# A change to a kernel

A Trainium2 kernel in raw Bass. Each change is traced through the code before it is run; then its result is given, and at the end why.

## The inputs

From the reference program:

~~~python
D_MODEL = 2048
BATCH = 1
SEQ = 256
DEPTH = 2
N_A_LAYERS = DEPTH // 2
N_B_LAYERS = DEPTH - N_A_LAYERS
RMS_EPS = 1e-6
L2_EPS = 1e-6
NEG_INF = -1e30
FORCE_SCORE = 1e4
GDN_QK_HEADS = 16
GDN_V_HEADS = 32
GDN_HEAD_DIM = 128
GDN_QK_DIM = GDN_QK_HEADS * GDN_HEAD_DIM
GDN_V_DIM = GDN_V_HEADS * GDN_HEAD_DIM
GDN_CONV_DIM = 2 * GDN_QK_DIM + GDN_V_DIM
GDN_CONV = 4
GDN_CHUNK = 64
GDN_IN_DIM = GDN_CONV_DIM + GDN_V_DIM + 2 * GDN_V_HEADS
NSA_HEADS = 16
NSA_KV_GROUPS = 4
NSA_HEADS_PER_GROUP = NSA_HEADS // NSA_KV_GROUPS
NSA_HEAD_DIM = 128
NSA_Q_DIM = NSA_HEADS * NSA_HEAD_DIM
NSA_IN_DIM = NSA_Q_DIM + 3 * NSA_HEADS
NSA_KV_DIM = 6 * NSA_KV_GROUPS * NSA_HEAD_DIM
CMP_BLOCK = 32
CMP_STRIDE = 16
CMP_HIDDEN = 256
SEL_BLOCK = 64
SEL_COUNT = 16
WINDOW = 512
Q_BLOCK = 128
SEL_RATIO = SEL_BLOCK // CMP_STRIDE
SEL_OVERLAP_W = (1.0, 2.0, 2.0, 2.0, 1.0)
FFN_HIDDEN = -(-8 * D_MODEL // (3 * 256)) * 256
kernel_name = "yoco_gdn_nsa_hybrid"
~~~

The reference program's inputs, by name, type and shape:

~~~text
x: float32 [1, 256, 2048]
mixer_norm_g: float32 [2, 2048]
ffn_norm_g: float32 [2, 2048]
ffn_w_gate_up: float32 [2, 2048, 11264]
ffn_w_down: float32 [2, 5632, 2048]
gdn_w_in: float32 [1, 2048, 12352]
gdn_conv_w: float32 [1, 4, 8192]
gdn_a_log: float32 [1, 32]
gdn_dt_bias: float32 [1, 32]
gdn_out_norm_g: float32 [1, 128]
gdn_w_out: float32 [1, 4096, 2048]
kv_norm_g: float32 [2048]
kv_w: float32 [2048, 3072]
cmp_pos: float32 [32, 128]
cmp_w1_k: float32 [4096, 256]
cmp_w2_k: float32 [256, 128]
cmp_w1_v: float32 [4096, 256]
cmp_w2_v: float32 [256, 128]
nsa_w_in: float32 [1, 2048, 2096]
nsa_w_out: float32 [1, 2048, 2048]
final_norm_g: float32 [2048]
~~~

## The kernel

This version passes the check below. Parts that the changes do not touch are left out, as marked.

~~~python
import concourse.bass as bass
from concourse import mybir
from contextlib import ExitStack
P = 128
SEQ, DM = 256, 2048
NT = SEQ // P
KT = DM // P
COLS = 512
CHK = 4
CHUNK = CHK * COLS
PIECE = CHUNK // 2
WS = 4
# ... lines 13 to 16 left out
KVG = 4
CB = 15
CMPB = 32
# ... lines 20 to 31 left out
K_ID, K_TRI, K_ONE, K_CAP, K_STRT, K_M1, K_M1T, K_LV = [P * i for i in range(8)]
K_D1 = K_LV + MASKED * P
K_D0 = K_D1 + P
K_CD = K_D1 + 2 * P
K_CV = K_CD + NT * CB
K_SL = K_CV + NT * CB
K_EPS = K_SL + 16
K_NH = K_EPS + 1
K_END = K_NH + 8
A_CONV, A_GAIN = 0, GROUPS * 32
A_ALOG = A_GAIN + 5 * KT
A_DT = A_ALOG + HEADS
A_ONG = A_DT + HEADS
A_POS = A_ONG + 1
A_END = A_POS + CMPB
GW = 36
AW = 28
PREP, SOLVE, OUT, ONCE = "prep", "solve", "out", "once"
# ... lines 50 to 56 left out
    if it in (0, 1):
        return slots | {16 + 2 * n: ("z", n) for n in range(8)}
    return slots | {16 + n: ("out", n) for n in range(8)} | {24 + n: ("z", n) for n in range(8)}
# ... lines 60 to 71 stand in the diff
    (15, "fill", None, PREP), (15, "s", 0, SOLVE), (15, "silu_qk", None, PREP), (16, "ks", 1, SOLVE),
    (16, "squares", None, PREP), (17, "v1", 0, SOLVE), (17, "ss", 0, PREP), (18, "v_t", 1, PREP), (18, "o", 0, SOLVE),
    (19, "osum", None, SOLVE), (19, "factors", None, PREP), (19, "qkn", None, PREP), (20, "k_t", 0, PREP),
    (20, "oscale", None, SOLVE), (21, "gb", 0, PREP), (22, "conv_v0", None, PREP), (22, "decay", None, PREP),
    (23, "o_t", 1, SOLVE), (24, "beta", None, PREP), (24, "kkqk", 1, PREP), (25, "lt", 1, PREP),
    (26, "at", 0, PREP), (26, "init", None, PREP), (27, "conv_v1", None, PREP), (28, "silu_v", None, PREP),
    (29, "v_t2", 0, PREP)]
# ... lines 79 to 85 stand in the diff
    (15, "o_t", 0, ATT), (15, "q_t", 1, PROJ)]
ATT_STEPS.sort(key=lambda e: e[0])
def steps_at(table, hs, which):
    return [(n, p, w) for h, n, p, w in table if h == hs and w in which]
class Phase:
    def __init__(self, start, lists, lo=0, hi=0, body=()):
        self.start, self.lo, self.hi = dict(start), lo, hi
        self.per = {k: sum(q == k for q, _ in body) for k in start}
# ... lines 94 to 106 left out
    def before(self, name, it):
        key = it if isinstance(it, int) and it in self.base else "body"
        pair, at = self.index[key][name]
        value = self.base[key][pair] + at
        return value if key != "body" else (it - self.lo) * self.per[pair] + value
    def after(self, name, it):
        return self.before(name, it) + 1
def gdn_uses(it, which):
    uses, slots = [], gdn_slots(it)
    for hs in range(32):
        part, n = slots.get(hs, (None, 0))
        if part == "out" and n % 2:
            uses.append((f"a{gdn_acc(part, n)}", f"out{n // 2}"))
        if part not in (None, "out") and n == 7:
# ... lines 121 to 143 left out
CMP_USES = [("a0", "hid0"), ("a1", "hid1"), ("x0", "hid_t"), ("x1", "w2")]
ZERO = {"a0": 0, "a1": 0, "x0": 0, "x1": 0}
NORM0 = Phase(ZERO, {0: NORM_USES})
GDN = Phase(NORM0.end, {0: gdn_uses(0, (PREP, ONCE)), 1: gdn_uses(1, (PREP, SOLVE)),
# ... lines 148 to 152 left out
KV = Phase(NORM2.end, {0: KV_USES})
CMP = Phase(KV.end, {0: CMP_USES})
NORM3 = Phase(CMP.end, {0: NORM_USES})
ATTN = Phase(NORM3.end, {0: att_uses((PROJ, ONCE)), 1: att_uses((PROJ, ATT)), 4: att_uses((ATT, OUT)),
# ... lines 157 to 173 left out
def build(nc, stream, consts, params, tails, w2, gfin, x, out):
    f32, f32r = mybir.dt.float32, mybir.dt.float32r
    ALU, ACT, AX = mybir.AluOpType, mybir.ActivationFunctionType, mybir.AxisListType
    MUL, ADD, SUB = ALU.mult, ALU.add, ALU.subtract
    ds = bass.ds
    D_SC = float(P) ** -0.5
    ONE = dict(start=True, stop=True)
    ctx = ExitStack()
    def sb(name, shape, dt=f32):
# ... lines 183 to 187 left out
    with ctx:
        RAW = sb("RAW", [P, RAWS, CHUNK])
        W_HI, W_LO = (sb(n, [P, WS, PIECE], f32r) for n in ("W_HI", "W_LO"))
        X_HI, X_LO = (sb(n, [P, KT * SEQ], f32r) for n in ("X_HI", "X_LO"))
        A_HI, A_LO = (sb(n, [P, CHK * SEQ], f32r) for n in ("A_HI", "A_LO"))
        H = sb("H", [P, NT, DM])
        K, PRM = sb("K", [P, K_END]), sb("PRM", [P, A_END])
        GA, GP, CW, SM = sb("GA", [P, GROUPS * GW]), sb("GP", [P, GW]), sb("CW", [P, 32]), sb("SM", [P, 24])
        TR, UR, NR, YR, YC, YD = (sb(n, [P, 1024], f32r) for n in ("TR", "UR", "NR", "YR", "YC", "YD"))
        Y_OF = [YR] * MASKED + [YC, YD]
        WORK = sb("WORK", [P, 13 * 1024 + 384])
        ACC = [psum(f"ACC{i}") for i in range(2)]
        SIDE = [psum(f"SIDE{i}") for i in range(2)]
        def w(off, n):
            return WORK[:, off:off + n]
        def tiles2(ap):
            return ap.rearrange("p (t n) -> p t n", t=NT)
        def units(ap, n=P):
            return ap.rearrange("p (u n) -> p u n", n=n)
# ... lines 207 to 211 left out
        def every(at, n=8):
# ... lines 213 to 220 left out
        cq, cv, qkn, vb, E, ES, N, AT, UF, zs = [w(2064 + 1024 * i, 1024) for i in range(10)]
        S, kd = w(2064 + 10240, 512), w(2064 + 10752, 512)
# ... lines 223 to 227 left out
        vS = [w(2624, 1024), w(3648, 1024)]
        b0 = 4672
# ... lines 230 to 236 stand in the diff
        scc, scb, small = w(b0 + 8192, 120), w(b0 + 8320, 120), w(b0 + 8448, 64)
        gsig = w(b0 + 8512, 96)
        hn = tiles2(w(8 * 1024, NT * DM))
        gfs = w(2 * 1024, DM)
        (in_head, in_const, tail_in, w2_in, fin_in, pad_zero, hi_ready, lo_ready, w_used, x_hi, sumsq, rstd, tail_hi, tail_lo,
         gate_abs, gate_exp, gate_ea, gate_ln, gate_g, gate_cum, gate_fac, conv_done, silu_done, sq_done, rb_done,
         qkn_done, gp_ready, gbc_done, dif_done, exp_done, lt_hi, tu_fill, tu_ready, osq_done, osum_done,
         ors_done, o_scaled, act_hi, xp_done, xp_hi, xp_lo, mx_done, p_exp, sc_max, sc_exp, pc_ready,
         att_done, y_done, out_done, dve_chain, pool_chain) = (sem(n) for n in (
             "in_head in_const tail_in w2_in fin_in pad_zero hi_ready lo_ready w_used x_hi sumsq rstd tail_hi tail_lo "
# ... lines 247 to 253 left out
        side_full = [sem(f"side_full{i}") for i in range(2)]
        side_out = [sem(f"side_out{i}") for i in range(2)]
# ... lines 256 to 276 left out
        def products(pe, c, h, acc, hi, lo, first, last, base=0):
            pe.wait_ge(lo_ready, c + (h + 1))
            for q in range(2):
                for t in range(NT):
                    dst = ACC[acc][:, t * COLS:(t + 1) * COLS]
                    at = (base + 2 * (h % 2) + q) * SEQ + t * P
                    wh, wl = (b[:, h % WS, q * COLS:(q + 1) * COLS] for b in (W_HI, W_LO))
# ... lines 284 to 287 left out
        def turn(pairs, p):
            for to, src in pairs:
                m = nc.tensor.transpose(SIDE[p][:, to:to + P], src, ident)
            m.then_inc(side_full[p], 1)
        def by_block(buf):
            return [((b * NT + t) * P, buf[:, t * COLS + b * P:t * COLS + (b + 1) * P])
                    for b in range(4) for t in range(NT)]
        def by_unit(buf):
            return [((hl * NT + t) * P, buf[:, (t * 4 + hl) * P:(t * 4 + hl + 1) * P])
                    for t in range(NT) for hl in range(4)]
        def norm_tensor(pe, norm, r, ready):
            wait_past(pe, side_out[r % 2], norm.before(f"norm{r}", 0))
            if ready:
# ... lines 301 to 317 stand in the diff
                m = nc.tensor.matmul(SIDE[p][:, u * P:(u + 1) * P], lhs[:, at + u * P:at + (u + 1) * P],
                                     rhs[:, u * P:(u + 1) * P], **ONE)
            m.then_inc(side_full[p], 1)
        def gdn_step_tensor(pe, name, p, g, it):
            if p is None:
                return
            wait_past(pe, side_out[p], GDN.before(name, it))
# ... lines 325 to 331 stand in the diff
                for t in range(NT):
                    nc.tensor.matmul(dst[:, 32 * t:32 * t + 32], tri, gg[:, t, :], **ONE)
                nc.tensor.matmul(dst[:, 64:96], ones, gg[:, 0, :], **ONE).then_inc(side_full[0], 1)
            elif name == "qk_t":
                pe.wait_ge(acc_out[0], GDN.after("qk", it))
                turn(by_block(tokraw), p)
            elif name == "v_t":
                pe.wait_ge(acc_out[0], GDN.after("v", it))
                turn(by_block(tokraw), p)
            elif name == "ss":
# ... lines 342 to 344 left out
                m.then_inc(side_full[p], 1)
# ... lines 346 to 348 left out
            elif name == "gb":
# ... lines 350 to 352 left out
                m.then_inc(side_full[p], 1)
            elif name == "kkqk":
# ... lines 355 to 362 left out
                m.then_inc(side_full[p], 1)
# ... lines 364 to 367 left out
            elif name in ("lt", "at"):
                pe.wait_ge(side_out[1], GDN.after("kkqk", it))
                src = ES if name == "lt" else E
                turn([(u * P, src[:, u * P:(u + 1) * P]) for u in range(8)], p)
            elif kind == "y":
# ... lines 373 to 375 left out
                else:
                    pe.wait_ge(side_out[1], GDN.after(f"t{lv - 1}", it))
                unit_products(p, NR, TR)
            elif kind == "t":
                pe.wait_ge(side_out[0], GDN.after(f"y{lv}", it))
# ... lines 381 to 383 left out
            elif name == "nw":
                pe.wait_ge(side_out[1], GDN.after("t5", it))
                unit_products(p, N, TR[:, :].bitcast(f32))
            elif name == "ru":
                pe.wait_ge(side_out[1], GDN.after("nw", it))
                unit_products(p, YR, UR)
            elif name == "v0":
                pe.wait_ge(side_out[0], GDN.after("ru", it))
                unit_products(p, UF, vb, 4)
            elif name == "s":
                pe.wait_ge(side_out[1], GDN.after("v0", it))
                unit_products(p, kd, E, 4)
            elif name == "ks":
                pe.wait_ge(side_out[0], GDN.after("s", it))
# ... lines 398 to 402 left out
                m.then_inc(side_full[p], 1)
            elif name == "v1":
                pe.wait_ge(side_out[1], GDN.after("ks", it))
                unit_products(p, UF, vb[:, 512:1024], 4, 512)
            elif name == "o":
                pe.wait_ge(side_out[0], GDN.after("v1", it))
# ... lines 409 to 412 left out
        def gdn_tensor(pe, it):
            which, c, pieces = gdn_which(it), gdn_c(it), gdn_pieces(it)
            for hs in range(32):
                part, n, h = pieces.get(hs, (None, 0, 0))
                if part == "out":
                    acc, k = gdn_acc(part, n), n // 2
                    if n % 2 == 0:
                        pe.wait_ge(acc_out[acc], GDN.before(f"out{k}", it))
                        if k == 0:
                            pe.wait_ge(side_out[1], GDN.after("o_t", it - 1))
# ... lines 423 to 425 left out
                elif part:
                    acc, k = gdn_acc(part, n), n // 2
                    if n == 0:
                        wait_past(pe, acc_out[acc], GDN.before(part, it))
# ... lines 430 to 436 left out
        def ffn_tensor(pe, ph, base, norm, it, nxt):
# ... lines 438 to 440 left out
            for k in range(12):
                if k < 8 and not final_:
                    if k % 4 == 0:
                        pe.wait_ge(acc_out[k // 4], ph.before("up" if k else "gate", it))
# ... lines 445 to 448 left out
                if k >= 8 and not first:
                    pe.wait_ge(acc_out[k % 2], ph.before(f"down{k - 8}", it))
                    if k == 8:
                        pe.wait_ge(side_out[0], ph.before("hid_t", it) if not final_ else ph.end["x0"])
# ... lines 453 to 456 left out
            if not final_:
                pe.wait_ge(side_out[0], ph.before("hid_t", it))
# ... lines 459 to 462 left out
        def kv_tensor(pe):
            for s in range(6):
                acc = s % 2
                pe.wait_ge(acc_out[acc], KV.before(f"kv{s}", 0))
                for k in range(4):
                    if s == 0:
                        pe.wait_ge(side_out[k % 2], NORM2.after(f"norm{k}", 0))
                    for half in range(2):
                        products(pe, 2 * B_KV, 8 * s + 2 * k + half, acc, X_HI, X_LO, k == 0, k == 3, 4 * k)
                    if k == 0 and s - 1 in KV_TURNED:
                        pe.wait_ge(side_out[1 - acc], KV.before(f"kv_t{s - 1}", 0))
                        pe.wait_ge(acc_out[1 - acc], KV.after(f"kv{s - 1}", 0))
                        turn(by_block(tkv[1 - acc]), 1 - acc)
        def compress_tensor(pe):
            for kv in range(2):
                pe.wait_ge(xp_lo, kv + 1)
                pe.wait_ge(acc_out[kv], CMP.before(f"hid{kv}", 0))
                for k in range(8):
# ... lines 481 to 499 stand in the diff
            pe.wait_ge(w2_in, 16)
            for kt in range(2):
                nc.tensor.matmul(SIDE[1][:, 0:60], w2s[:, kt * P:(kt + 1) * P], hcT[:, kt * 64:kt * 64 + 60],
                                 start=kt == 0, stop=kt == 1)
            for gq in range(KVG):
                for kt in range(2):
                    at = (2 + kt) * 64 + gq * CB
                    m = nc.tensor.matmul(SIDE[1][0:CB, COLS + gq * P:COLS + (gq + 1) * P], hcT[:, at:at + CB],
                                         w2s[:, 256 + kt * P:256 + (kt + 1) * P], start=kt == 0, stop=kt == 1)
            m.then_inc(side_full[1], 1)
        def att_step_tensor(pe, name, p, g, it):
            wait_past(pe, side_out[p], ATTN.before(name, it))
# ... lines 512 to 518 stand in the diff
                for hl in range(4):
                    m = nc.tensor.matmul(dst[:, hl * SEQ:(hl + 1) * SEQ], qT[:, hl * SEQ + P:(hl + 1) * SEQ],
                                         kT[b][:, ds(g * SEQ, SEQ)], **ONE)
                m.then_inc(side_full[p], 1)
            elif name[:3] == "sc0":
                for hl in range(4):
                    m = nc.tensor.matmul(dst[:, hl * P:(hl + 1) * P], qT[:, hl * SEQ:hl * SEQ + P],
                                         kT[b][:, ds(g * SEQ, P)], **ONE)
                m.then_inc(side_full[p], 1)
# ... lines 528 to 533 left out
            elif name[:2] == "pv" and b >= 0:
                pe.wait_ge(side_out[0], ATTN.after(f"pt1{name[-1]}", it))
                pe.wait_ge(side_out[1], ATTN.after(f"pt0{name[-1]}", it))
# ... lines 537 to 543 left out
                m.then_inc(side_full[p], 1)
            elif name == "scc":
# ... lines 546 to 548 left out
                m.then_inc(side_full[p], 1)
            elif name == "ptc":
# ... lines 551 to 553 left out
                m.then_inc(side_full[p], 1)
            elif name == "pvc":
                pe.wait_ge(side_out[0], ATTN.after("ptc", it))
# ... lines 557 to 559 left out
                m.then_inc(side_full[p], 1)
# ... lines 561 to 563 left out
            elif name == "q_t":
                pe.wait_ge(acc_out[0], ATTN.after("q", it))
                turn(by_block(qtok), p)
        def att_tensor(pe, it):
            c, which = att_c(it), att_which(it)
            for hs in range(16):
                j, half = hs // 2, hs % 2
                if j < 4 and PROJ in which:
                    if hs == 0:
                        pe.wait_ge(acc_out[0], ATTN.before("q", it))
# ... lines 574 to 576 left out
                if j >= 4 and OUT in which:
                    acc = (j + 1) % 2
                    if half == 0:
                        pe.wait_ge(acc_out[acc], ATTN.before(f"out{j - 4}", it))
                        if j == 4:
                            pe.wait_ge(side_out[0], ATTN.before("sc1a", it) if ATT in which else ATTN.end["x0"])
# ... lines 583 to 589 left out
        def split_hi(act, c, h):
# ... lines 591 to 595 left out
            nc.scalar.activation(W_HI[:, h % WS, :], raw_piece(h), ACT.Copy).then_inc(hi_ready, 1)
        def take_out(act, p, n, dst, src=None, func=ACT.Copy, **more):
            act.wait_ge(side_full[p], n)
            nc.scalar.activation(dst, SIDE[p][:, :] if src is None else src, func, **more).then_inc(side_out[p], 1)
        def stripe_out(acc, dst, scale, func=ACT.Copy):
# ... lines 601 to 604 left out
        def norm_scalar(act, norm, nth, r, gain):
            act.wait_ge(side_full[r % 2], norm.after(f"norm{r}", 0))
            for q in range(4):
                kt = 4 * r + q
# ... lines 609 to 611 left out
        def squares(act, nth, ready, to):
# ... lines 613 to 615 left out
            for t in range(NT):
                if t:
                    act.wait_ge(sumsq, 2 * nth + 1)
                nc.scalar.activation(to[t], H[:, t, :], ACT.Square, accum_out=sumsq_c[:, t:t + 1]).then_inc(sumsq, 1)
        def act_in_scalar(act, p, n, used, gain=1.0):
# ... lines 621 to 633 stand in the diff
                nc.scalar.activation(spl, spl, ACT.Exp, scale=-1.0).then_inc(gate_exp, 1)
                act.wait_ge(gate_exp, 2)
                nc.scalar.activation(spl, spl, ACT.Ln, bias=1.0).then_inc(gate_ln, 1)
            elif name == "gates2":
# ... lines 638 to 640 left out
            elif name in ("qk_t", "v_t"):
                wait_past(act, conv_done, g * 4 + (2 if name == "v_t" else 0))
                take_out(act, p, n, cin[:, :, 3:3 + SEQ], SIDE[p][:, :].rearrange("p (b n) -> p b n", n=SEQ))
            elif name == "silu_qk":
                act.wait_ge(conv_done, g * 4 + 2)
                nc.scalar.activation(cq, cq, ACT.Silu).then_inc(silu_done, 1)
# ... lines 647 to 649 left out
            elif name == "silu_v":
                act.wait_ge(conv_done, g * 4 + 4)
                nc.scalar.activation(cv, cv, ACT.Silu).then_inc(silu_done, 1)
# ... lines 653 to 656 left out
            elif name == "fill":
                eye = [every(K_ID)[:, :, w_::2] for w_ in range(2)]
                nc.scalar.activation(units(TR[:, :])[:, :, 1::2], eye[1], ACT.Copy)
                nc.scalar.activation(units(UR[:, :])[:, :, 0::2], eye[0], ACT.Copy).then_inc(tu_fill, 1)
            elif name == "factors":
                act.wait_ge(gp_ready, g + 1)
                nc.scalar.activation(units(E), each(GP[:, 8:16]), ACT.Copy).then_inc(gbc_done, 1)
            elif name == "decay":
                act.wait_ge(dif_done, g + 1)
                nc.scalar.activation(E, E, ACT.Exp).then_inc(exp_done, 1)
            elif name == "lt":
                act.wait_ge(side_full[p], n)
                nc.scalar.activation(NR[:, :], SIDE[p][:, :], ACT.Copy).then_inc(lt_hi, 1)
            elif name == "at":
                take_out(act, p, n, AT)
            elif name == "y4":
                act.wait_ge(side_full[p], n)
# ... lines 674 to 686 left out
            elif name == "osum":
                act.wait_ge(side_out[0], GDN.after("o", it))
# ... lines 689 to 691 left out
        def gdn_scalar(act, it):
            which, c, pieces = gdn_which(it), gdn_c(it), gdn_pieces(it)
            a_free = c + max([h + 1 for part, n, h in pieces.values() if part == "out"] or [16])
            for hs in range(32):
                part, n, h = pieces.get(hs, (None, 0, 0))
# ... lines 697 to 714 left out
        def ffn_scalar(act, ph, base, it, nrm, nxt):
            c = ffn_c(base, it)
            first, final_ = (isinstance(it, int) and it == n for n in (0, FBLK))
            for k in range(12):
# ... lines 719 to 722 left out
                if k == 3:
                    act.wait_ge(w_used, c + 8)
                    act.wait_ge(acc_out[1], ph.before("up", it))
# ... lines 726 to 735 left out
        def kv_scalar(act):
            act.wait_ge(rstd, 3)
            for s in range(6):
                acc = s % 2
                for k in range(8):
                    split_hi(act, 2 * B_KV, 8 * s + k + WS)
                    if s == 5 and k == 4:
                        blocks_hi(act, 0)
                    if k == 2 and s - 1 in KV_TURNED:
# ... lines 745 to 765 stand in the diff
        def att_step_scalar(act, name, p, g, it, used):
# ... lines 767 to 772 stand in the diff
                                             scale=SM[:, 6 + t:7 + t])
                i.then_inc(side_out[0], 1)
            elif name[:2] == "sc" and b >= 0:
                t = int(name[2])
                sm, wd = (sm1, SEQ) if t else (sm0, P)
                act.wait_ge(mx_done, g * 4 + (2 * b + 2 - t))
                for hl in range(4):
                    part = sm[:, hl * wd:(hl + 1) * wd]
                    at = b * 8 + t * 4 + hl
                    i = nc.scalar.activation(part, part, ACT.Exp, bias=mxs[:, t * 4 + hl:t * 4 + hl + 1],
# ... lines 783 to 814 left out
        def split_lo(dve, c, h):
# ... lines 816 to 818 left out
            nc.vector.tensor_tensor(W_LO[:, h % WS, :], raw_piece(h), W_HI[:, h % WS, :].bitcast(f32),
                                    SUB).then_inc(lo_ready, 1)
        def norm_vector(dve, norm, nth, r, gain):
            dve.wait_ge(x_hi, 4 * nth + r + 1)
            for q in range(4):
                kt = 4 * r + q
# ... lines 825 to 829 left out
        def add_to_h(dve, n, acc, stripe):
            dve.wait_ge(w_used, n)
            dst = H[:, :, stripe * COLS:(stripe + 1) * COLS]
            nc.vector.tensor_tensor(dst, dst, tiles2(ACC[acc][:, :]), ADD).then_inc(acc_out[acc], 1)
        def act_in_vector(dve, p, nth, gain=None):
            dve.wait_ge(act_hi, nth)
            hi = A_HI[:, :].bitcast(f32)
            if gain is None:
                i = nc.vector.tensor_tensor(A_LO[:, :], SIDE[p][:, :], hi, SUB)
            else:
                i = nc.vector.scalar_tensor_tensor(A_LO[:, :], SIDE[p][:, :], gain, hi, MUL, SUB)
# ... lines 841 to 848 stand in the diff
        GAg = GA[:, :].rearrange("p (g c) -> p g c", c=GW)
        def heads(ap):
            return ap.rearrange("p (g h) -> p g h", h=4)
        def conv(link, dst, nth, blocks):
            for tap in range(4):
                for b in blocks:
                    wc = CW[:, 16 * nth + 4 * b + tap:16 * nth + 4 * b + tap + 1]
                    d, src = dst[:, b * SEQ:(b + 1) * SEQ], cin[:, b, tap:tap + SEQ]
# ... lines 857 to 863 left out
        def gates1_vector(dve, link, n):
            dve.wait_ge(side_full[0], n)
# ... lines 866 to 882 left out
        def gates2_vector(dve, link, n):
            dve.wait_ge(side_full[0], n)
            nc.vector.tensor_copy(gcl, SIDE[0][:, 0:96]).then_inc(side_out[0], 1)
            dve.wait_ge(side_out[0], n)
            nc.vector.tensor_tensor(kdx, gcl[:, 64:96], gcl[:, 0:32], SUB).then_inc(gate_cum, 1)
# ... lines 888 to 895 left out
            link(nc.vector.scalar_tensor_tensor(GAg[:, :, 24:28], heads(bet[:, 1, :]), -1.0, heads(egc), MUL, MUL))
        def gdn_step_vector(dve, link, name, p, g, it):
# ... lines 898 to 904 stand in the diff
            elif name == "conv_qk0":
                link(nc.vector.tensor_copy(CW[:, :], PRM[:, ds(g * 32 + A_CONV, 32)]))
                dve.wait_ge(side_out[1], GDN.after("qk_t", it))
# ... lines 908 to 910 left out
            elif name == "conv_v0":
                dve.wait_ge(side_out[1], GDN.after("v_t", it))
# ... lines 913 to 921 left out
            elif name == "k_t":
                dve.wait_ge(side_full[p], n)
# ... lines 924 to 928 left out
            elif name == "gb":
                dve.wait_ge(side_full[p], n)
                nc.vector.tensor_tensor(units(E), each(GP[:, 16:24]), units(side[:, :]), SUB).then_inc(side_out[p], 1)
                dve.wait_ge(side_out[p], n)
                nc.vector.tensor_tensor(units(E), units(E), every(K_CAP), ALU.min).then_inc(dif_done, 1)
# ... lines 934 to 936 left out
            elif name == "kkqk":
                dve.wait_ge(side_full[p], n)
# ... lines 939 to 943 left out
            elif name == "v_t2":
                dve.wait_ge(side_full[p], n)
                nc.vector.tensor_tensor(units(vb), units(side[:, :]), each(GP[:, 0:8]), MUL).then_inc(side_out[p], 1)
            elif name == "lt":
                dve.wait_ge(lt_hi, g + 1)
                nc.vector.tensor_tensor(units(N), units(side[:, :]), every(K_STRT), MUL).then_inc(side_out[p], 1)
# ... lines 950 to 957 left out
            elif kind == "y" and lv < MASKED:
                dve.wait_ge(side_full[p], n)
                nc.vector.tensor_tensor(units(YR[:, :]), units(side[:, :]), every(K_LV + lv * P), MUL)\
                  .then_inc(side_out[p], 1)
            elif kind in ("t", "u"):
                buf, cols = (TR, 0) if kind == "t" else (UR, 1)
                dve.wait_ge(side_full[p], n)
                part = halves(buf[:, :], lv, cols)
                nc.vector.tensor_tensor(part, part.bitcast(f32), halves(side[:, :], lv, cols), SUB)\
                  .then_inc(side_out[p], 1)
            elif name == "nw":
                dve.wait_ge(side_full[p], n)
                link(nc.vector.scalar_tensor_tensor(UF, TR[:, :].bitcast(f32), -1.0, side[:, :], MUL, SUB))
                nc.vector.tensor_tensor(units(YR[:, :]), units(UF), every(K_ID), ADD).then_inc(side_out[p], 1)
            elif name == "ru":
                dve.wait_ge(side_full[p], n)
                nc.vector.tensor_tensor(UF, UR[:, :].bitcast(f32), side[:, :], ADD).then_inc(side_out[p], 1)
            elif name == "ks":
                dve.wait_ge(side_full[p], n)
                nc.vector.tensor_tensor(units(vb[:, 0:512]), units(side[:, 512:1024]), each(GP[:, 28:32], 4), MUL)
                for hl in range(4):
                    part = vb[:, 512 + hl * P:512 + (hl + 1) * P]
# ... lines 980 to 982 left out
            elif name == "o":
                dve.wait_ge(side_full[p], n)
# ... lines 985 to 990 left out
            elif name == "oscale":
                dve.wait_ge(acc_out[1], GDN.after("z", it - 1))
                link(nc.vector.tensor_tensor(ES, ES, zs, MUL))
                dve.wait_ge(ors_done, g + 1)
                nc.vector.tensor_tensor(units(ES), units(ES), each(ors_c), MUL).then_inc(o_scaled, 1)
            elif name == "o_t":
                act_in_vector(dve, p, g + 1, ong_col)
        def gdn_vector(dve, link, it):
            which, c, pieces = gdn_which(it), gdn_c(it), gdn_pieces(it)
            for hs in range(32):
                part, n, h = pieces.get(hs, (None, 0, 0))
# ... lines 1002 to 1035 left out
        def blocks_vector(dve, kv):
            src = kvT[kv].rearrange("p (g n r) -> p g n r", g=KVG, r=16)
            dst = XP[:, 0:CMPB * 60].rearrange("p (h r g n) -> p h r g n", h=2, g=KVG, n=CB)
            for half in range(2):
                for gq in range(KVG):
                    tok = src[:, gq, half:half + CB, :].rearrange("p n r -> p r n")
                    pos = PRM[:, A_POS + 16 * half:A_POS + 16 * half + 16]
                    i = nc.vector.tensor_tensor(dst[:, half, :, gq, :], tok, each(pos, 16, CB), ADD)
            i.then_inc(xp_done, 1)
        def kv_vector(dve):
            for h in range(2 * C_KV):
                split_lo(dve, 2 * B_KV, h + WS)
                if h == 32:
                    dve.wait_ge(side_out[0], KV.after("kv_t0", 0))
                    blocks_vector(dve, 0)
                if h == 2 * C_KV - 2:
# ... lines 1052 to 1059 stand in the diff
            blocks_vector(dve, 1)
            blocks_rest(dve, 1)
            for h in range(2 * C_CMP):
                split_lo(dve, 2 * B_CMP, h + WS)
        slp, gcol = GP[:, 24:28], GP[:, 0:24]
        sums, mxs, coef, cmx = small[:, 0:24], small[:, 24:32], small[:, 32:40], small[:, 40:48]
        def weigh(dve, link, p, n, b, dst):
            link(nc.vector.reciprocal(coef, sums[:, b[0] * 8:b[0] * 8 + 8]))
            link(nc.vector.tensor_tensor(coef, coef, gcol[:, b[1] * 8:b[1] * 8 + 8], MUL))
            dve.wait_ge(side_full[p], n)
            nc.vector.tensor_tensor(units(dst), units(SIDE[p][:, :]), each(coef), MUL).then_inc(side_out[p], 1)
            dve.wait_ge(side_out[p], n)
# ... lines 1072 to 1078 stand in the diff
                gv = GA[:, 0:KVG * AW].rearrange("p (g c) -> p g c", c=AW)
                for t in range(NT):
                    for br in range(3):
                        src = gsig[:, t * 48 + br * 16:t * 48 + br * 16 + 16].rearrange("p (g h) -> p g h", h=4)
                        nc.vector.tensor_copy(gv[:, :, br * 8 + t * 4:br * 8 + t * 4 + 4], src)
                link(nc.vector.tensor_copy(gv[:, :, 24:28], K[:, K_SL:K_SL + 16].rearrange("p (g h) -> p g h", h=4)))
            elif name[:2] == "sc" and b >= 0:
# ... lines 1086 to 1089 left out
                dve.wait_ge(side_full[p], n)
# ... lines 1091 to 1104 left out
            elif name == "scc":
# ... lines 1106 to 1109 left out
                dve.wait_ge(side_full[p], n)
                nc.vector.tensor_tensor(scc, scb, SIDE[p][:, 0:8 * CB], ADD).then_inc(side_out[p], 1)
                dve.wait_ge(side_out[p], n)
                link(nc.vector.reduce_max(cmx, units(scc, CB), axis=AX.X))
                nc.vector.tensor_tensor(units(scc, CB), units(scc, CB), each(cmx, 8, CB), SUB).then_inc(sc_max, 1)
                dve.wait_ge(sc_exp, g + 1)
                link(nc.vector.reduce_sum(sums[:, 16:24], units(scc, CB), axis=AX.X))
                for t in range(NT):
                    seen = K[:, K_CV + t * CB:K_CV + (t + 1) * CB].unsqueeze(1).broadcast_to([P, 4, CB])
                    part = units(scc, CB)[:, 4 * t:4 * t + 4, :]
                    i = nc.vector.tensor_tensor(part, part, seen, MUL)
                i.then_inc(pc_ready, 1)
            elif name == "pvc":
                weigh(dve, link, p, n, (2, 0), tmpo)
                nc.vector.tensor_tensor(oacc, oacc, tmpo, ADD).then_inc(att_done, 1)
# ... lines 1125 to 1141 left out
        def rstd_pool(pool, link, nth):
            pool.wait_ge(sumsq, 2 * nth + 2)
# ... lines 1144 to 1152 left out
        def _(sp):
# ... lines 1154 to 1167 left out
            sp.dma_start(K[:, P:], consts[:, P:]).then_inc(in_const, 16)
            sp.dma_start(tailraw, tails[:, 0:KT * 64]).then_inc(tail_in, 16)
# ... lines 1170 to 1179 left out
            sp.dma_start(w2s, w2).then_inc(w2_in, 16)
            sp.dma_start(tailraw2, tails[:, KT * 64:]).then_inc(tail_in, 16)
# ... lines 1182 to 1309 left out
def constants():
    import numpy as np
    i = np.arange(P)
    K = np.zeros((P, K_END), np.float32)
# ... lines 1314 to 1322 left out
    for lv in range(MASKED):
        K[:, K_LV + lv * P:K_LV + (lv + 1) * P] = couples(i[:, None], i, 2 << lv)
    FAR = 1e33
    for t in range(NT):
        tok = (t * P + i)[:, None]
        key = np.arange((t + 1) * P)[None]
        if t == NT - 1:
            K[:, K_D1:K_D1 + 2 * P] = np.where(key <= tok, tok - key, FAR)
        n = np.arange(CB)[None]
        ok = 16 * n + CMPB - 1 <= tok
        K[:, K_CD + t * CB:K_CD + (t + 1) * CB] = np.where(ok, tok - (16 * n + (CMPB - 1) / 2), FAR)
        K[:, K_CV + t * CB:K_CV + (t + 1) * CB] = ok
    K[:, K_SL:K_SL + 16] = -(2.0 ** (-8.0 * np.arange(1, 17) / 16))
    K[:, K_EPS] = EPS
    K[:, K_NH:] = -0.5
    return K
def layout(inputs):
    import numpy as np
    f = np.ascontiguousarray
    def chunked(wm, kts, c0):
        return [wm[(k0) * P:(k0 + CHK) * P, c0:c0 + COLS].reshape(CHK, P, COLS).transpose(1, 0, 2).reshape(P, CHUNK)
                for k0 in kts]
    win, wout = inputs["gdn_w_in"][0], inputs["gdn_w_out"][0]
    stream = np.empty((CHUNKS, P, CHUNK), np.float32)
    at = 0
# ... lines 1348 to 1379 left out
    nin, nout = inputs["nsa_w_in"][0], inputs["nsa_w_out"][0]
    for it in range(KVG + 2):
# ... lines 1382 to 1390 left out
    for g in range(GROUPS):
        for nth in range(2):
            for b in range(4):
                c0 = (256 * g + b * P if b < 2 else QK + 256 * g + (b - 2) * P) if nth == 0 else 2 * QK + COLS * g + b * P
                col = A_CONV + g * 32 + nth * 16 + b * 4
# ... lines 1396 to 1398 left out
    for n, gv in enumerate(gains):
        prm[:, A_GAIN + n * KT:A_GAIN + (n + 1) * KT] = gv.reshape(KT, P).T
    prm[:, A_ALOG:A_ALOG + HEADS] = inputs["gdn_a_log"][0][None]
    prm[:, A_DT:A_DT + HEADS] = inputs["gdn_dt_bias"][0][None]
# ... lines 1403 to 1409 stand in the diff
    return {"stream": stream, "consts": constants(), "params": prm, "tails": f(tails), "w2": f(w2), "gfin": f(gfin),
            "x": f(inputs["x"][0])}
def kernel(**inputs):
    import numpy as np
    import concourse.bacc as bacc
    from concourse.bass_utils import run_bass_kernel_spmd
    arrays = layout({k: np.asarray(v) for k, v in inputs.items()})
    nc = bacc.Bacc("TRN2", target_bir_lowering=False, num_devices=1)
    args = [nc.dram_tensor(k, a.shape, mybir.dt.float32, kind="ExternalInput").ap() for k, a in arrays.items()]
    out = nc.dram_tensor("out", (SEQ, DM), mybir.dt.float32, kind="ExternalOutput").ap()
# ... lines 1420 to 1422 left out
~~~

## The check

Each version is built for the chip and then run in the instruction-level simulator with its race detector on. The run must end, and the outputs must be finite and agree with the reference within bounds. A version can fail by a data race, a semaphore race, a deadlock, NaN or inf, wrong values, a read of memory that it has not written, or a refusal by the build. The simulator fills memory that was never written with NaN and refuses most reads of bytes that still belong to an earlier tile. The race detector takes semaphore waits and drains, with what follows from them, as order. Queue order serves between TensorE's matmuls and transposes, except in the row-tile case below; on another engine it does not order a compute instruction's write after an earlier compute instruction's read, whatever the distance. It also counts as data races, when nothing orders them, two engines on one PSUM bank and 32-partition quadrant, reads included; two matmuls from different row tiles of one tiling mode into one bank and quadrant; and two Pool instructions in which different Q7 cores both read or both write the same 16 partitions, the cores being counted from each operand's start partition. A wait on an engine's compute instruction covers its earlier compute instructions. Most reads of SBUF or PSUM bytes last written under another tensor's name are refused, padding included.

## Change 1, to the kernel above

~~~diff
--- before.py
+++ after.py
@@ -60,12 +60,12 @@
 def gdn_acc(part, n):
     return (n // 2 + 1) % 2 if part == "out" else GDN_ACC[part]
 GDN_STEPS = [
-    (7, "gates1", 0, ONCE),
+    (7, "gates1", 0, ONCE), (9, "gates1b", 0, ONCE),
     (0, "y0", 0, SOLVE), (1, "t0", 1, SOLVE), (1, "u0", 0, SOLVE),
     (2, "y1", 0, SOLVE), (3, "t1", 1, SOLVE), (3, "u1", 0, SOLVE),
     (4, "y2", 0, SOLVE), (5, "t2", 1, SOLVE), (5, "u2", 0, SOLVE),
     (6, "y3", 0, SOLVE), (7, "t3", 1, SOLVE), (7, "u3", 0, SOLVE),
-    (12, "gates2", 0, ONCE),
+    (13, "gates2", 0, ONCE),
     (8, "y4", 0, SOLVE), (9, "t4", 1, SOLVE), (9, "u4", 0, SOLVE), (9, "qk_t", 1, PREP),
     (10, "y5", 0, SOLVE), (10, "conv_qk0", None, PREP), (11, "t5", 1, SOLVE), (11, "u5", 0, SOLVE),
     (12, "nw", 1, SOLVE), (13, "ru", 0, SOLVE), (14, "v0", 1, SOLVE), (14, "conv_qk1", None, PREP),
@@ -79,7 +79,7 @@
 GDN_STEPS.sort(key=lambda e: e[0])
 PROJ, ATT = "proj", "att"
 ATT_STEPS = [
-    (7, "gates", 0, ONCE),
+    (7, "gates", 0, ONCE), (9, "gates_f", 0, ONCE),
     (0, "sc1a", 0, ATT), (0, "sc0a", 1, ATT), (2, "pt1a", 0, ATT), (2, "pt0a", 1, ATT), (4, "pva", 0, ATT),
     (5, "sc1b", 0, ATT), (5, "sc0b", 1, ATT), (7, "pt1b", 0, ATT), (7, "pt0b", 1, ATT), (9, "pvb", 0, ATT),
     (9, "scc", 1, ATT), (11, "ptc", 0, ATT), (13, "pvc", 1, ATT),
@@ -230,7 +230,7 @@
         tkv, kvT = [w(b0, 1024), w(b0 + 1024, 1024)], [w(b0 + 2048, 1024), w(b0 + 3072, 1024)]
         KV_TO = {0: kvT[0], 1: kvT[1], 2: kT[0], 4: kT[1]}
         XP, hc, hcT = w(b0 + 4096, 2048), w(b0 + 6144, 512), w(b0 + 6656, 256)
-        w2s, tailraw2 = w(b0 + 7168, 512), w(b0 + 7680, KT * 48)
+        w2s, tailraw2 = w(b0 + 7168, 512), w(b0 + 7680, KT * 64)
         qtok, qT, sm1, p1T, oacc, tmpo = [w(b0 + 1024 * i, 1024) for i in range(6)]
         sm0, p0T = w(b0 + 6144, 512), w(b0 + 6656, 512)
         pcT = WORK[0:CB, b0 + 7168:b0 + 8192]
@@ -301,17 +301,22 @@
                 pe.wait_ge(acc_out[ready[0]], ready[1])
             turn([((q * NT + t) * P, H[:, t, (4 * r + q) * P:(4 * r + q + 1) * P]) for q in range(4)
                   for t in range(NT)], r % 2)
-        def tail_tensor(pe, nth, n, width):
+        def tail_tensor(pe, nth, n):
             wait_past(pe, side_out[0], n)
             pe.wait_ge(tail_lo, nth + 1)
+            for kt in range(KT):
+                both = (A_HI, A_LO)[kt // 8][:, kt % 8 * P:(kt % 8 + 1) * P]
+                at = slice(kt * SEQ, (kt + 1) * SEQ)
+                nc.tensor.matmul(SIDE[0][:, 0:SEQ], both, X_HI[:, at], start=kt == 0, stop=False)
+                m = nc.tensor.matmul(SIDE[0][:, 0:SEQ], both, X_LO[:, at], start=False, stop=kt == KT - 1)
+            m.then_inc(side_full[0], 1)
+        def tail_fold(pe, n, turned):
+            pe.wait_ge(side_out[0], n)
             for t in range(NT):
-                dst = SIDE[0][:, t * COLS:t * COLS + width]
-                for kt in range(KT):
-                    at = kt * SEQ + t * P
-                    wh, wl = (b[:, kt * width:(kt + 1) * width] for b in (A_HI, A_LO))
-                    nc.tensor.matmul(dst, X_HI[:, at:at + P], wh, start=kt == 0, stop=False)
-                    nc.tensor.matmul(dst, X_HI[:, at:at + P], wl, start=False, stop=False)
-                    m = nc.tensor.matmul(dst, X_LO[:, at:at + P], wh, start=False, stop=kt == KT - 1)
+                for half in range(2):
+                    m = nc.tensor.matmul(SIDE[0][:, t * COLS:t * COLS + 64], turned[:, t * P:(t + 1) * P],
+                                         K[:, K_ID + 64 * half:K_ID + 64 * half + 64], start=half == 0,
+                                         stop=half == 1)
             m.then_inc(side_full[0], 1)
         def unit_products(p, lhs, rhs, n=8, at=0):
             for u in range(n):
@@ -325,7 +330,9 @@
             dst = SIDE[p]
             kind, lv = name[0], int(name[1:]) if name[1:].isdigit() else None
             if name == "gates1":
-                tail_tensor(pe, 0, 0, 64)
+                tail_tensor(pe, 0, GDN.before(name, it))
+            elif name == "gates1b":
+                tail_fold(pe, GDN.before(name, it), E)
             elif name == "gates2":
                 pe.wait_ge(in_const, 16)
                 pe.wait_ge(gate_g, 1)
@@ -481,19 +488,21 @@
                     h = 8 * kv + k
                     pe.wait_ge(lo_ready, 2 * B_CMP + h + 1)
                     for q in range(4):
-                        at = kv * 2048 + (4 * k + q) * 60
+                        at = kv * 2048 + (4 * k + q) % 16 * 120
+                        both = (X_HI if k < 4 else X_LO)[:, at:at + P]
                         wh, wl = (b[:, h % WS, q * 256:(q + 1) * 256] for b in (W_HI, W_LO))
                         d = ACC[kv][:, 0:256]
-                        nc.tensor.matmul(d, X_HI[:, at:at + P], wh, start=k == 0 and q == 0, stop=False)
-                        nc.tensor.matmul(d, X_HI[:, at:at + P], wl, start=False, stop=False)
-                        m = nc.tensor.matmul(d, X_LO[:, at:at + P], wh, start=False, stop=k == 7 and q == 3)
+                        nc.tensor.matmul(d, both, wh, start=k == 0 and q == 0, stop=False)
+                        m = nc.tensor.matmul(d, both, wl, start=False, stop=k == 7 and q == 3)
                     m.then_inc(w_used, 1)
             for kv in range(2):
                 pe.wait_ge(acc_out[kv], CMP.after(f"hid{kv}", 0))
             pe.wait_ge(side_out[0], CMP.before("hid_t", 0))
             for i in range(4):
-                m = nc.tensor.transpose(SIDE[0][:, i * 64:i * 64 + 60], hc[0:60, i * P:(i + 1) * P],
-                                        K[0:60, K_ID:K_ID + 60])
+                for half in range(2):
+                    m = nc.tensor.matmul(SIDE[0][:, i * 64:i * 64 + 60], hc[0:120, i * P:(i + 1) * P],
+                                         K[0:120, K_ID + 60 * half:K_ID + 60 * half + 60], start=half == 0,
+                                         stop=half == 1)
             m.then_inc(side_full[0], 1)
             pe.wait_ge(side_out[1], CMP.before("w2", 0))
             pe.wait_ge(side_out[0], CMP.after("hid_t", 0))
@@ -512,7 +521,9 @@
             dst = SIDE[p]
             b = "ab".find(name[-1])
             if name == "gates":
-                tail_tensor(pe, 1, ATTN.before(name, it), 48)
+                tail_tensor(pe, 1, ATTN.before(name, it))
+            elif name == "gates_f":
+                tail_fold(pe, ATTN.before(name, it), tmpo)
             elif name[:3] == "sc1":
                 if b == 0:
                     pe.wait_ge(side_out[1], ATTN.before("sc0a", it))
@@ -621,13 +632,19 @@
             act.wait_ge(w_used, used)
             act.wait_ge(side_full[p], n)
             nc.scalar.activation(A_HI[:, :], SIDE[p][:, :], ACT.Copy, scale=gain).then_inc(act_hi, 1)
+        def pairs64(buf):
+            return buf[:, :].rearrange("p (k two n) -> p k two n", two=2, n=64)
         def tail_scalar(act, nth, raw):
             act.wait_ge(tail_in, 16 * nth + 16)
-            nc.scalar.activation(A_HI[:, 0:raw.shape[1]], raw, ACT.Copy).then_inc(tail_hi, 1)
+            for half, buf in enumerate((A_HI, A_LO)):
+                i = nc.scalar.activation(pairs64(buf)[:, :, 0, :], units(raw[:, half * 512:half * 512 + 512], 64), ACT.Copy)
+            i.then_inc(tail_hi, 1)
         def gdn_step_scalar(act, name, p, g, it, used):
             n = GDN.after(name, it) if p is not None else None
             kind = name[0] if name[1:].isdigit() else name
             if name == "gates1":
+                take_out(act, 0, n, E[:, 0:SEQ], SIDE[0][:, 0:SEQ])
+            elif name == "gates1b":
                 act.wait_ge(gate_abs, 1)
                 nc.scalar.activation(bet, bav[:, :, 0:32], ACT.Exp, scale=-1.0).then_inc(gate_exp, 1)
                 nc.scalar.activation(eal, PRM[:, A_ALOG:A_ALOG + HEADS], ACT.Exp).then_inc(gate_ea, 1)
@@ -745,21 +762,25 @@
                         take_out(act, 1 - acc, KV.after(f"kv_t{s - 1}", 0), KV_TO[s - 1])
                 act.wait_ge(w_used, 2 * B_KV + 8 * s + 8)
                 stripe_out(acc, vS[(s - 3) // 2] if s in (3, 5) else tkv[acc], rstd_c)
+        def pairs60(buf, kv):
+            return buf[:, kv * 2048:kv * 2048 + 1920].rearrange("p (i two n) -> p i two n", two=2, n=60)
         def blocks_hi(act, kv):
             act.wait_ge(w_used, 2 * B_CMP - (0 if kv else 4))
             act.wait_ge(xp_done, kv + 1)
-            nc.scalar.activation(X_HI[:, kv * 2048:kv * 2048 + 1920], XP[:, 0:1920], ACT.Copy).then_inc(xp_hi, 1)
+            for half, dst in enumerate((X_HI, X_LO)):
+                i = nc.scalar.activation(pairs60(dst, kv)[:, :, 0, :], units(XP[:, half * 960:half * 960 + 960], 60), ACT.Copy)
+            i.then_inc(xp_hi, 1)
         def compress_scalar(act):
             blocks_hi(act, 1)
             for kv in range(2):
                 for k in range(8):
                     split_hi(act, 2 * B_CMP, 8 * kv + k + WS)
                 act.wait_ge(w_used, 2 * B_CMP + 8 * kv + 8)
-                nc.scalar.activation(hc[0:60, kv * 256:(kv + 1) * 256], ACC[kv][0:60, 0:256], ACT.Silu)\
+                nc.scalar.activation(hc[0:120, kv * 256:(kv + 1) * 256], ACC[kv][0:120, 0:256], ACT.Copy)\
                   .then_inc(acc_out[kv], 1)
             def rows(ap):
                 return ap.rearrange("p (i n) -> p i n", n=64)[:, :, 0:60]
-            take_out(act, 0, CMP.after("hid_t", 0), rows(hcT), rows(SIDE[0][:, 0:256]))
+            take_out(act, 0, CMP.after("hid_t", 0), rows(hcT), rows(SIDE[0][:, 0:256]), ACT.Silu)
             act.wait_ge(side_full[1], CMP.after("w2", 0))
             nc.scalar.activation(kcT[:, 0:60], SIDE[1][:, 0:60], ACT.Copy)
             nc.scalar.activation(vc, SIDE[1][0:CB, COLS:2 * COLS], ACT.Copy).then_inc(side_out[1], 1)
@@ -767,6 +788,8 @@
             n = ATTN.after(name, it)
             b = "ab".find(name[-1])
             if name == "gates":
+                take_out(act, 0, n, tmpo[:, 0:SEQ], SIDE[0][:, 0:SEQ])
+            elif name == "gates_f":
                 act.wait_ge(side_full[0], n)
                 for t in range(NT):
                     i = nc.scalar.activation(gsig[:, t * 48:(t + 1) * 48], SIDE[0][:, t * COLS:t * COLS + 48], ACT.Exp,
@@ -841,8 +864,10 @@
             i.then_inc(side_out[p], 1)
         def tail_vector(dve, nth, raw):
             dve.wait_ge(tail_hi, nth + 1)
-            n = raw.shape[1]
-            nc.vector.tensor_tensor(A_LO[:, 0:n], raw, A_HI[:, 0:n].bitcast(f32), SUB).then_inc(tail_lo, 1)
+            for half, buf in enumerate((A_HI, A_LO)):
+                i = nc.vector.tensor_tensor(pairs64(buf)[:, :, 1, :], units(raw[:, half * 512:half * 512 + 512], 64),
+                                            pairs64(buf)[:, :, 0, :].bitcast(f32), SUB)
+            i.then_inc(tail_lo, 1)
         ba = w(12 * 1024, 512)
         bav, bet, spl, gg = (tiles2(ba[:, a:b]) for a, b in ((0, 128), (128, 192), (192, 256), (256, 320)))
         gcl, eal, kdx, egc = ba[:, 320:416], ba[:, 416:448], ba[:, 448:480], ba[:, 480:512]
@@ -898,7 +923,7 @@
             n = GDN.after(name, it) if p is not None else None
             kind, lv = (name[0], int(name[1:])) if name[1:].isdigit() else (name, None)
             side = SIDE[p] if p is not None else None
-            if name == "gates1":
+            if name == "gates1b":
                 gates1_vector(dve, link, n)
             elif name == "gates2":
                 gates2_vector(dve, link, n)
@@ -1052,8 +1077,11 @@
                     blocks_rest(dve, 0)
         def blocks_rest(dve, kv):
             dve.wait_ge(xp_hi, kv + 1)
-            at = slice(kv * 2048, kv * 2048 + 1920)
-            nc.vector.tensor_tensor(X_LO[:, at], XP[:, 0:1920], X_HI[:, at].bitcast(f32), SUB).then_inc(xp_lo, 1)
+            for half, dst in enumerate((X_HI, X_LO)):
+                part = pairs60(dst, kv)
+                i = nc.vector.tensor_tensor(part[:, :, 1, :], units(XP[:, half * 960:half * 960 + 960], 60),
+                                            part[:, :, 0, :].bitcast(f32), SUB)
+            i.then_inc(xp_lo, 1)
         def compress_vector(dve):
             dve.wait_ge(xp_lo, 1)
             dve.wait_ge(side_out[1], KV.after("kv_t1", 0))
@@ -1072,7 +1100,7 @@
         def att_step_vector(dve, link, name, p, g, it):
             n = ATTN.after(name, it)
             b = "ab".find(name[-1])
-            if name == "gates":
+            if name == "gates_f":
                 dve.wait_ge(side_out[0], n)
                 link(nc.vector.tensor_scalar(gsig, gsig, 1.0, None, ADD))
                 link(nc.vector.reciprocal(gsig, gsig))
@@ -1403,7 +1431,8 @@
     prm[:, A_ONG] = inputs["gdn_out_norm_g"][0]
     prm[:, A_POS:A_POS + CMPB] = inputs["cmp_pos"].T
     tails = np.concatenate([win[:, 6 * QK:].reshape(KT, P, 64).transpose(1, 0, 2).reshape(P, -1),
-                            nin[:, 2048:].reshape(KT, P, 48).transpose(1, 0, 2).reshape(P, -1)], 1)
+                            np.pad(nin[:, 2048:].reshape(KT, P, 48), ((0, 0), (0, 0), (0, 16))).transpose(1, 0, 2)
+                            .reshape(P, -1)], 1)
     w2 = np.concatenate([inputs[n].reshape(2, P, P).transpose(1, 0, 2).reshape(P, 256)
                          for n in ("cmp_w2_k", "cmp_w2_v")], 1)
     gfin = np.repeat(inputs["final_norm_g"][None], P, 0)
~~~

### Trace

1. Hunks in order.
- Tables: `gates1b` is added at 9 and `gates2` moves 12→13; `gates_f` is added at 9. All use side 0 and ONCE.
- `tailraw2` grows from 768 to 1024 columns.
- `tail_tensor` is rewritten (bank 0 of SIDE[0], columns 0:256) and `tail_fold` is new.
- GDN dispatch: `gates1`, then `gates1b` with `E`.
- `compress_tensor` uses hi/lo pairs inside X_HI and X_LO, and folds `hc[0:120]`.
- Attention dispatch folds through `tmpo`.
- ACT: `tail_scalar` writes A_HI and A_LO; `take_out` into `E` and `tmpo`; `blocks_hi` writes X_HI and X_LO; Silu moves to the `hid_t` eviction.
- DVE: `tail_vector`, `blocks_rest` and dispatch names.
- Host: the second tail is padded from 48 to 64.

2. Tail packing. Is every stationary column written? Raw has 16·64 = 1024 columns. For half 0, `raw[:, 0:512]` becomes [P,8,64] and goes to slot 0 of each 128-column pair of A_HI; half 1 fills A_LO the same way. DVE writes slot 1 of both buffers. PE reads `(A_HI, A_LO)[kt // 8][:, kt % 8 * P:...]`: kt=0 takes A_HI 0:128, kt=7 takes 896:1024, kt=8 takes A_LO 0:128, kt=15 takes A_LO 896:1024. All are written, and `tail_lo` follows `tail_hi`. Both `then_inc` calls sit on the second instruction, and a wait covers earlier instructions of that engine.

3. Arithmetic of the tail. Output partitions 0–63 hold hi·X and 64–127 hold lo·X, tokens along 256 columns of one bank. Start is only at kt=0 and the 31 later matmuls accumulate. The fold has lhsT `turned[:, t*P:(t+1)*P]` (128×128) and identity columns 64·half. Half 0 yields rows 0–63 and half 1 adds rows 64–127, giving [token, 64] at `t * COLS`. The two t groups lie in different banks, each opened and closed before the next. The layout `gates1_vector` and the Exp read is restored, so the per-token `scale=SM[:, 6 + t:7 + t]` still applies. Both fold operands are f32.

4. Could ACT's new write of A_LO race with an earlier reader? At tail 0 nothing precedes it. At tail 1 the last users are FFN products, which read both buffers with `w_used` on the product's end; the call site is left out. The old code already needed that order for A_HI, and PE reads of both buffers sit in the same products. DVE's earlier A_LO writes were consumed by PE before those. No separate order is missing in the printed lines.

5. Semaphore counts in GDN it=0. Side 0 sees gates1, gates1b, gates2, ss and so on. With x0=B on entry, PE gates1 waits side_out[0] ≥ B and raises side_full to B+1. ACT waits B+1, writes `E[:, 0:SEQ]` and raises side_out to B+1. `tail_fold` waits `before("gates1b")` = B+1. DVE then waits side_full B+2. gates2 waits `before` = B+2, raised inside `gates1_vector`, partly left out but already the single release of its slot. DVE has no `gates1` branch now, so no double increment arises there.

6. Does the order of steps deadlock? PE hs 9 needs ACT's hs 7 step, which needs PE hs 7 and splits at most WS=4 ahead. ACT hs 9 waits `gate_abs` from DVE hs 9, which needs PE hs 9's fold. In the sorted table `gates1b` precedes `qk_t`, so the fold is issued before `qk_t`'s own wait on acc_out[0]. `gate_g` is needed at PE hs 13, after DVE hs 9. No cycle closes.

7. Is `E` free at hs 7 to 9? E is columns 6160–7184. At it=0 no SOLVE step runs, and the next PREP writer is ACT `factors` at 19, gated by `gp_ready`, which comes after the gates that DVE takes from the fold's side_full. An earlier scratch use by `squares` would precede gates1 through tail_hi, tail_lo and PE. The write-after-read closes on that chain.

8. Names. `"ab".find` on `gates_f` gives -1, so no `b >= 0` branch is taken; `gates` also gives -1. In GDN, `"ates1b".isdigit()` is false.

9. Attention: `tmpo` is b0+5120..6144, over XP (b0+4096..6144). XP's last readers are ACT `blocks_hi` and DVE `blocks_rest`, both before xp_lo=2, which PE waited for long before gates. ACT's copy waits for that PE's side_full. The next `tmpo` writers are in ATT, from it=1, behind later PE steps.

10. `tailraw2`: b0=4672, so 12352..13376, inside 13·1024+384 = 13696. It now overlaps small (13120..13184) and gsig (13184..13280). gsig is written by ACT at `gates_f` after side_full, after PE's `tail_lo` wait, so both readers of raw are finished. small is written by attention steps on DVE after its wait on side_out[0], and its sums also by ACT after its wait on `mx_done`. Before the load, kd (12816..13328) already overlapped the old range; 13328..13376 may hold something from the left-out lines 223–227, and the DMA's wait is left out too. The DMA shapes agree: `tails[:, KT * 64:]` is now 1024 columns after the pad.

11. Compression write into X_LO while KV still runs: `blocks_hi(act, 0)` waits `2 * B_CMP - 4`, so in stripe 5 only k=2,3 remain, with base 8 and 12, meaning columns from 8·256 = 2048. The new writes reach 1919 in both buffers. The same products read both buffers, so this is disjoint. DVE's X_HI slot-1 write follows xp_hi. For kv=1 the wait is for all of 2·B_CMP and columns run 2048..3967.

12. Reads: `at` is kv·2048 + ((4k+q)%16)·120. k=0,q=0 gives 0; k=3,q=3 gives X_HI 1800..1928; k=4,q=0 gives X_LO 0; k=7,q=3 gives X_LO 1800..1928. The eight columns 1920..1927 hold older norm data in the same tensor, written, and affect only output partitions 120–127, which nothing reads. XP rows i<16 are in X_HI and i≥16 in X_LO, matching weight block 4k+q.

13. Fold of hidden: `hc[0:120]` is copied without Silu. Each i uses start at half 0 and stop at half 1 within bank 0, finished before the next start clears bits, so completed data stays. The sum hi+lo lands on 60 columns, then Silu in `take_out(..., ACT.Silu)`, whose func is the sixth parameter. Silu after the sum is the right order. acc_out and side_out are each raised once. K=120 contraction rows from partition 0 are legal.

14. norm3 rewrites X_HI (ACT) and X_LO (DVE). ACT waits the norm transposes' side_full, later on PE than every compression matmul; DVE waits x_hi. This covers the crossed writers.

15. Weighing: no fault appears in the printed lines. The riskiest new access is ACT's write of X_LO during the last KV stripe, closed by `act.wait_ge(w_used, 2 * B_CMP - (0 if kv else 4))` with the column split at 2048. The residual doubt is the unseen wait for the wider `tailraw2` load. The forecast is a pass.

Verdict before the run: it passes the check (chance of passing: 83 in 100).

### Result

The version passed the check. It also gave the right result on a Trainium2 chip.

## Why change 1 passed

A near version failed with a data race:

~~~text
PsumBankConflict: PSUM bank conflict (core 0): PE WRITE(SIDE0) and the earlier PE WRITE(SIDE0) both use PSUM bank 4, partitions 0-31, and nothing orders them: the earlier instruction is PE instruction #185 and engine PE is only synchronized with PE instructions through #160. PSUM collision: two Tensor Engine matmuls from different row tiles (stationary operands at SBUF partitions 0 and 64, tiling mode 64x128) write the same PSUM bank quadrant (partitions 0-127 and 0-127) without ordering. The PE array runs different row tiles of one tiling mode concurrently; on trn2 this is NRT error 1004 (PSUM_COLLISION) at 4 or more fp32 columns per matmul and silently wrong sums at 1-2 columns.
[cut]
~~~

From that version to this one:

~~~diff
--- before.py
+++ after.py
@@ -38,6 +38,5 @@
 K_EPS = K_SL + 16
 K_NH = K_EPS + 1
-K_FOLD = K_NH + 8
-K_END = K_FOLD + 60
+K_END = K_NH + 8
 A_CONV, A_GAIN = 0, GROUPS * 32
 A_ALOG = A_GAIN + 5 * KT
@@ -316,7 +315,6 @@
             for t in range(NT):
                 for half in range(2):
-                    rows = slice(64 * half, 64 * half + 64)
-                    m = nc.tensor.matmul(SIDE[0][:, t * COLS:t * COLS + 64], turned[rows, t * P:(t + 1) * P],
-                                         K[rows, K_ID + 64 * half:K_ID + 64 * half + 64], start=half == 0,
+                    m = nc.tensor.matmul(SIDE[0][:, t * COLS:t * COLS + 64], turned[:, t * P:(t + 1) * P],
+                                         K[:, K_ID + 64 * half:K_ID + 64 * half + 64], start=half == 0,
                                          stop=half == 1)
             m.then_inc(side_full[0], 1)
@@ -502,6 +500,8 @@
             pe.wait_ge(side_out[0], CMP.before("hid_t", 0))
             for i in range(4):
-                m = nc.tensor.matmul(SIDE[0][:, i * 64:i * 64 + 60], hc[0:120, i * P:(i + 1) * P],
-                                     K[0:120, K_FOLD:K_FOLD + 60], **ONE)
+                for half in range(2):
+                    m = nc.tensor.matmul(SIDE[0][:, i * 64:i * 64 + 60], hc[0:120, i * P:(i + 1) * P],
+                                         K[0:120, K_ID + 60 * half:K_ID + 60 * half + 60], start=half == 0,
+                                         stop=half == 1)
             m.then_inc(side_full[0], 1)
             pe.wait_ge(side_out[1], CMP.before("w2", 0))
@@ -1363,6 +1363,5 @@
     K[:, K_SL:K_SL + 16] = -(2.0 ** (-8.0 * np.arange(1, 17) / 16))
     K[:, K_EPS] = EPS
-    K[:, K_NH:K_FOLD] = -0.5
-    K[:120, K_FOLD:] = i[:120, None] % 60 == i[:60]
+    K[:, K_NH:] = -0.5
     return K
 def layout(inputs):
~~~

The easiest place to break is `tail_fold`. It must add output rows 0–63 (weight high part) and 64–127 (low part) into one PSUM region. The passing version gives both matmuls the whole stationary operand, `turned[:, t * P:(t + 1) * P]`. It picks the half through the moving operand, `K[:, K_ID + 64 * half:K_ID + 64 * half + 64]`. Both contractions span 128 partitions from partition 0, so they share one row tile, and TensorE queue order is enough for start and accumulate.

The near version sliced both operands with `rows = slice(64 * half, 64 * half + 64)`. Its message names stationary operands at SBUF partitions 0 and 64, tiling mode 64x128, both writing SIDE0 bank 4. That fits the `half` 0 and `half` 1 matmuls, with nothing between them. The message gives instruction #185 but not the source line. The differing lines settle it: only the `rows` slices start an operand at partition 64, and the version without them passed.

The deciding rule is in the message, and the Trainium skill's PSUM page agrees: different row tiles may not access one bank at the same time, and software must order them. The compression fold starts at partition 0 in both versions (`hc[0:120]`), so its rewrite from `K_FOLD` to two identity slices does not bear on this fault.

The trace in hindsight. The forecast was right. Step 3 decided the fold: it recorded the 128×128 `lhsT` and the identity columns, and separate banks for the two `t` groups. It never asked whether the two `half` matmuls, which share a bank, come from one row tile. Step 13 likewise noted contraction "from partition 0" only as legal. The main risk was therefore closed in fact but not by its rule, and step 15 ranked the X_LO write first instead.

Step 4 rested on a call site that is left out, step 10 on a wait that is left out, and step 7 on left-out step bodies for who writes E next. The result settles the doubt over the wider `tailraw2` load and the columns up to 13376: no race or bad read was reported.

To carry over. When a change sums two partition halves into one PSUM region with successive matmuls, check the start partition and row count of each stationary operand. Halves at partitions 0 and 64 are different row tiles that queue order does not separate, while full-height operands with a selecting moving matrix stay in one tile.
